# A change to a kernel

A Trainium2 kernel in Tile for eight cores. Each change is traced through the code before it is run; then its result is given, and at the end why.

## The inputs

From the reference program:

~~~python
D_MODEL = 2048
BATCH = 1
SEQ = 256
DEPTH = 2
CHUNK = 64
N_EVEN = (DEPTH + 1) // 2
N_ODD = DEPTH // 2
D_A = D_MODEL // 2
A_HEADS = 8
A_HEAD_DIM = D_A // A_HEADS
CONV_W = 4
LRU_C = 8.0
D_B = D_MODEL // 2
B_GROUPS = 8
B_GROUP_DIM = D_B // B_GROUPS
B_BLOCK = 128
C_HEADS = 8
C_HEAD_DIM = (D_MODEL // 2) // C_HEADS
D_C = C_HEADS * C_HEAD_DIM
SB_QBLOCK = 128
D_D = D_MODEL // 2
POOL_WINDOWS = (2, 4, 8, 16)
D_GROUPS = len(POOL_WINDOWS)
D_GROUP_DIM = D_D // D_GROUPS
D_FF = -(-8 * D_MODEL // (3 * 256)) * 256
ALPHA = (2 * DEPTH) ** 0.25
BETA = (8 * DEPTH) ** -0.25
EPS = 1e-5
kernel_name = "hybrid_rglru_gmlp_stickbreak_pool_deepnorm"
_first_inputs = setup_float32
_narrow_inputs = setup_float32
~~~

The reference program's inputs, by name, type and shape, before any split over the cores:

~~~text
x: bfloat16 [1, 256, 2048]
c: bfloat16 [1, 2048]
ada_w: bfloat16 [2, 2048, 12288]
ada_b: bfloat16 [2, 12288]
norm_g: bfloat16 [2, 2, 2048]
norm_b: bfloat16 [2, 2, 2048]
ffn_w_gate: bfloat16 [2, 2048, 5632]
ffn_w_up: bfloat16 [2, 2048, 5632]
ffn_w_down: bfloat16 [2, 5632, 2048]
ab_w_in: bfloat16 [1, 2048, 4096]
ab_conv_w: bfloat16 [1, 4, 1024]
ab_conv_b: bfloat16 [1, 1024]
ab_w_r: bfloat16 [1, 8, 128, 128]
ab_b_r: bfloat16 [1, 8, 128]
ab_w_i: bfloat16 [1, 8, 128, 128]
ab_b_i: bfloat16 [1, 8, 128]
ab_lambda: bfloat16 [1, 1024]
ab_vnorm_g: bfloat16 [1, 1024]
ab_vnorm_b: bfloat16 [1, 1024]
ab_w_s: bfloat16 [1, 8, 128, 128]
ab_b_s: bfloat16 [1, 8, 128]
ab_w_out: bfloat16 [1, 2048, 2048]
cd_w_in: bfloat16 [1, 2048, 4096]
cd_w_pool: bfloat16 [1, 4, 256, 256]
cd_pool_scale: bfloat16 [1, 1024]
cd_w_out: bfloat16 [1, 2048, 2048]
~~~

## The kernel

This version passes the check below. Parts that the changes do not touch are left out, as marked.

~~~python
from concourse import mybir
import concourse.bass as bass
from concourse.masks import make_identity
BF = mybir.dt.bfloat16
F32 = mybir.dt.float32
ACT = mybir.ActivationFunctionType
OP = mybir.AluOpType
AX = mybir.AxisListType
ALL = ("core_a", "core_b", "hbm")
G8 = [list(range(8))]
ALPHA = 4 ** 0.25
EPS = 1e-5
def input_shard_spec():
    return {
# ... lines 15 to 19 left out
        "cd_w_out": (None, None, ALL),
        "ab_w_r": (None, ALL, None, None),
        "ab_w_i": (None, ALL, None, None),
        "ab_b_r": (None, ALL, None),
        "ab_b_i": (None, ALL, None),
        "ab_lambda": (None, ALL),
        "ab_conv_w": (None, None, ALL),
        "ab_conv_b": (None, ALL),
        "ab_vnorm_g": (None, ALL),
        "ab_vnorm_b": (None, ALL),
        "ab_w_s": (None, ALL, None, None),
        "ab_b_s": (None, ALL, None),
        "norm_g": (None, None, ALL),
        "norm_b": (None, None, ALL),
# ... lines 34 to 40 stand in the diff
    with (
        tc.sbuf_pool(name="const", bufs=1) as cp,
        tc.sbuf_pool(name="wts", bufs=1) as wp,
        tc.sbuf_pool(name="acts", bufs=1) as ap,
        tc.sbuf_pool(name="scr", bufs=2) as sp,
        tc.psum_pool(name="mm", bufs=6) as pm,
        tc.psum_pool(name="aux", bufs=2) as pa,
        tc.manual_schedule(engines={mybir.EngineType.SP, mybir.EngineType.PE, mybir.EngineType.DVE, mybir.EngineType.Activation}),
    ):
        body(tc, nc, pid, ins, outs[0], cp, wp, ap, sp, pm, pa)
def body(tc, nc, pid, ins, out, cp, wp, ap, sp, pm, pa):
    V, S, T, P, SY = nc.vector, nc.scalar, nc.tensor, nc.gpsimd, nc.sync
    def mm():
        return pm.tile([128, 512], F32, name="mm")
    def aux(dt=F32):
        return pa.tile([128, 512 if dt == F32 else 1024], dt, name="aux", tag="aux")
    hist = []
    small = []
    def load(dst, src):
        i = SY.dma_start(out=dst, in_=src)
# ... lines 61 to 67 stand in the diff
                mybir.DependencyInfo(mybir.DependencyClass.Sync, mybir.DependencyReason.DATA),
                reason="keep few loads in flight")
        hist.append(i)
    def load_ada(l, t):
        v = ins["ada_w"][l].rearrange("(p k) (t n) -> p k t n", p=128, t=6)
        ts = []
        for h in range(2):
            t_ = wp.tile([128, 8, 256], BF, name="ada", bufs=6)
            for j in range(2):
                load(t_[:, 4 * j:4 * j + 4, :], v[:, 8 * h + 4 * j:8 * h + 4 * j + 4, t, bass.ds(pid * 256, 256)])
            ts.append(t_)
        return ts
    def load_wout(name):
        v = ins[name][0].rearrange("(k p) n -> p k n", p=128)
        ts = []
        for h in range(4):
            t_ = wp.tile([128, 4, 256], BF, name="wout", bufs=4)
            load(t_[:], v[:, 4 * h:4 * h + 4, :])
            ts.append(t_)
        return ts
    def load_gu(l):
        res = []
        for a, (c0, n) in enumerate(((0, 384), (384, 320))):
            res.append([[], []])
            for c in range(4):
                for h, nm in enumerate(("ffn_w_gate", "ffn_w_up")):
                    t_ = wp.tile([128, 4, n], BF, name=f"gu{a}", bufs=8)
                    load(t_[:], ins[nm][l].rearrange("(k p) n -> p k n", p=128)[:, 4 * c:4 * c + 4, c0:c0 + n])
                    res[-1][h].append(t_)
        return res
    wd5 = wp.tile([128, 2048], BF, name="wd5")
    def load_wd(l):
        ws = []
        for k in range(6):
            n = 128 if k < 5 else 64
            t_ = wp.tile([128, 2048], BF, name="wd", bufs=5) if k < 5 else wd5
            for h in range(2):
                load(t_[0:n, h * 1024:(h + 1) * 1024], ins["ffn_w_down"][l][k * 128:k * 128 + n, h * 1024:(h + 1) * 1024])
            ws.append(t_)
        return ws
# ... lines 108 to 110 left out
    S.dma_start(out=cc16[:], in_=ins["c"][0].rearrange("(p k) -> p k", p=128))
    xo = cp.tile([128, 2, 256], BF, name="xo")
    S.dma_start(out=xo[:], in_=ins["x"][0].rearrange("(t p) d -> p t d", p=128)[:, :, bass.ds(pid * 256, 256)])
    lamc = cp.tile([128, 1], BF, name="lamc")
    S.dma_start(out=lamc[:], in_=ins["ab_lambda"].rearrange("a p -> p a"))
    rowsa = cp.tile([128, 128], BF, name="rowsa")
    V.memset(rowsa[:], 0.0)
    rows = cp.tile([128, 128], BF, name="rows")
    V.memset(rows[:], 0.0)
    adab = ins["ada_b"].rearrange("l (t r) -> (l t) r", t=6)
    for j in range(2):
        S.dma_start(out=rowsa[12 * j:12 * j + 12, :], in_=adab[:, bass.ds(pid * 256 + j * 128, 128)])
    wri = cp.tile([128, 2, 128], BF, name="wri")
    wsr = cp.tile([128, 128], BF, name="wsr")
    small.extend((
        (rows[R_VG:R_VG + 1, :], ins["ab_vnorm_g"][:, :]),
        (rows[R_VB:R_VB + 1, :], ins["ab_vnorm_b"][:, :]),
        (rows[R_BS:R_BS + 1, :], ins["ab_b_s"][0]),
        (rows[R_NG:R_NG + 8, :], ins["norm_g"].rearrange("a b (j n) -> (a b j) n", j=2)),
        (rows[R_NB:R_NB + 8, :], ins["norm_b"].rearrange("a b (j n) -> (a b j) n", j=2)),
        (rows[R_PS:R_PS + 8, :], ins["cd_pool_scale"].rearrange("a (e n) -> (a e) n", e=8)),
        (rows[R_CW:R_CW + 4, :], ins["ab_conv_w"][0]),
        (rows[R_BR:R_BR + 1, :], ins["ab_b_r"][0]),
        (rows[R_BI:R_BI + 1, :], ins["ab_b_i"][0]),
        (rows[R_CB:R_CB + 1, :], ins["ab_conv_b"][:, :]),
        (wri[:, 0, :], ins["ab_w_r"][0, 0]),
        (wri[:, 1, :], ins["ab_w_i"][0, 0]),
        (wsr[:], ins["ab_w_s"][0, 0]),
    ))
    ada_t = {}
    for t in range(2):
        ada_t[0, t] = load_ada(0, t)
    QORD = (3, 0, 1, 2)
    v = ins["ab_w_in"][0].rearrange("(k p) n -> p k n", p=128)
    win0 = wp.tile([128, 2, 4096], BF, name="win")
    for q in QORD:
        for h in range(2):
            c0 = q * 1024 + h * 512
            load(win0[:, :, c0:c0 + 512], v[:, :, c0:c0 + 512])
    ada_t[0, 2] = load_ada(0, 2)
    wout = load_wout("ab_w_out")
    ada_t[0, 3] = load_ada(0, 3)
    ada_t[0, 4] = load_ada(0, 4)
    gu0 = load_gu(0)
    wd0 = load_wd(0)
    ada_t[0, 5] = load_ada(0, 5)
    ada_t[1, 0] = load_ada(1, 0)
    ada_t[1, 1] = load_ada(1, 1)
    idb = cp.tile([128, 128], BF, name="idb")
    V.tensor_copy(out=idb[:], in_=idf[:])
    th = sp.tile([128, 16], F32, name="thc", bufs=1)
    S.activation(out=th[:], in_=cc16[:], func=ACT.Tanh, scale=0.5)
    V.tensor_scalar(out=th[:], in0=th[:], scalar1=0.5, scalar2=0.5, op0=OP.mult, op1=OP.add)
    csil = cp.tile([128, 16], BF, name="csil")
    V.tensor_tensor(out=csil[:], in0=th[:], in1=cc16[:], op=OP.mult)
    la = cp.tile([128, 1], F32, name="la")
    S.activation(out=la[:], in_=lamc[:], func=ACT.Softplus, scale=-1.0)
    onf = cp.tile([128, 128], F32, name="onf")
    V.memset(onf[:], 1.0)
    warm = cp.tile([128, 1], F32, name="warm")
    S.activation(out=warm[:], in_=onf[:, 0:1], func=ACT.Gelu_apprx_tanh)
    onb = cp.tile([128, 1], BF, name="onb")
    V.memset(onb[:], 1.0)
    nhalf = cp.tile([128, 2], F32, name="nhalf")
    V.memset(nhalf[:], -0.5)
    px = aux(BF)
    for j in range(2):
        for t in range(2):
            T.transpose(px[:, j * 256 + t * 128: j * 256 + t * 128 + 128], xo[:, t, j * 128:(j + 1) * 128], idb[:])
    ax = ap.tile([128, 2, 256], F32, name="ax", bufs=1)
    V.tensor_scalar(out=ax[:].rearrange("p a b -> p (a b)"), in0=px[:, 0:512], scalar1=ALPHA, scalar2=None, op0=OP.mult)
    adav = cp.tile([128, 2, 6, 2], F32, name="adav")
    def ada(l, t):
        aw = ada_t[l, t]
        pz = aux()
        r0 = 6 * l + t
        T.matmul(pz[:, 0:2], lhsT=rowsa[:], rhs=idb[:, r0:r0 + 13:12], start=True, stop=True)
        for k in range(16):
            for j in range(2):
                T.matmul(pz[:, j:j + 1], lhsT=aw[k // 8][:, k % 8, j * 128:(j + 1) * 128], rhs=csil[:, k:k + 1],
                         start=False, stop=True, skip_group_check=True)
        V.tensor_copy(out=adav[:, l, t, :], in_=pz[:, 0:2])
    def ng(l, s):
        return con["vecs"][:, R_NG + 4 * l + 2 * s:R_NG + 4 * l + 2 * s + 2]
    def nb(l, s):
        return con["vecs"][:, R_NB + 4 * l + 2 * s:R_NB + 4 * l + 2 * s + 2]
    def make_G(l, s):
        la_, t0 = (l, 3) if s == 0 else (l + 1, 0)
        gv = cp.tile([128, 3, 2], F32, name=f"gv{l}{s}")
        V.scalar_tensor_tensor(out=gv[:, 0, :], in0=adav[:, la_, t0 + 1, :], scalar=1.0, in1=ng(l, s), op0=OP.add, op1=OP.mult)
        V.scalar_tensor_tensor(out=gv[:, 1, :], in0=adav[:, la_, t0 + 1, :], scalar=1.0, in1=nb(l, s), op0=OP.add, op1=OP.mult)
        V.tensor_tensor(out=gv[:, 1, :], in0=gv[:, 1, :], in1=adav[:, la_, t0, :], op=OP.add)
        V.tensor_scalar(out=gv[:, 2, :], in0=gv[:, 0, :], scalar1=-1.0, scalar2=None, op0=OP.mult)
        return gv
    def gate1p(l, t):
        g = cp.tile([128, 2], F32, name=f"g1p{l}{t}")
        V.tensor_scalar(out=g[:], in0=adav[:, l, t, :], scalar1=1.0, scalar2=None, op0=OP.add)
        return g
    con = {}
    def consts1():
        pv = aux(BF)
        T.transpose(pv[:, 0:128], rows[:], idb[:])
        vecs = cp.tile([128, 128], F32, name="vecs")
        V.tensor_copy(out=vecs[:], in_=pv[:, 0:128])
        pbc = aux()
        for i, r in enumerate((R_VG, R_VB, R_BS)):
            T.matmul(pbc[:, i * 128:(i + 1) * 128], lhsT=idb[:, r:r + 1].broadcast_to([128, 128]), rhs=rows[:], start=True, stop=True)
        vgb = cp.tile([128, 2, 128], BF, name="vgb")
        V.tensor_copy(out=vgb[:].rearrange("p a b -> p (a b)"), in_=pbc[:, 0:256])
        bsb = cp.tile([128, 128], F32, name="bsb")
        V.tensor_copy(out=bsb[:], in_=pbc[:, 256:384])
        pw = aux(BF)
        T.transpose(pw[:, 0:128], wsr[:], idb[:])
        wst = cp.tile([128, 128], BF, name="wst")
        V.tensor_copy(out=wst[:], in_=pw[:, 0:128])
        V.memset(wst[64:128, 0:64], 0.0)
        con.update(vecs=vecs, vgb=vgb, bsb=bsb, wst=wst)
    def consts2():
        vecs = con["vecs"]
        Kp = cp.tile([128, 2], F32, name="Kp")
        V.tensor_scalar(out=Kp[:, 0:1], in0=la[:], scalar1=4.0, scalar2=None, op0=OP.mult)
        V.tensor_scalar(out=Kp[:, 1:2], in0=la[:], scalar1=-4.0, scalar2=None, op0=OP.mult)
        hb = cp.tile([128, 2], F32, name="hb")
        V.tensor_scalar(out=hb[:], in0=vecs[:, R_BR:R_BR + 2], scalar1=0.5, scalar2=None, op0=OP.mult)
        cdg = cp.tile([128, 4, 128], BF, name="cdg")
        for j in range(4):
            V.tensor_scalar(out=cdg[:, j, :], in0=idb[:], scalar1=vecs[:, R_CW + j:R_CW + j + 1], scalar2=None, op0=OP.mult)
        ngb = cp.tile([128, 2, 8], F32, name="ngb")
        V.tensor_scalar(out=ngb[:, 0, :], in0=vecs[:, R_NG:R_NG + 8], scalar1=ALPHA, scalar2=None, op0=OP.mult)
        V.tensor_scalar(out=ngb[:, 1, :], in0=vecs[:, R_NB:R_NB + 8], scalar1=ALPHA, scalar2=None, op0=OP.mult)
        con.update(Kp=Kp, hb=hb, cdg=cdg, ngb=ngb)
    ada(0, 0)
    ada(0, 1)
    sc1 = cp.tile([128, 2], F32, name="sc1")
    V.tensor_scalar(out=sc1[:], in0=adav[:, 0, 1, :], scalar1=1.0, scalar2=None, op0=OP.add)
    hT = ap.tile([128, 2, 256], BF, name="hT", tag="mb", bufs=1)
# ... lines 247 to 253 stand in the diff
    for b in (0, 2):
# ... lines 255 to 261 stand in the diff
    P.memset(act5[64:128, :], 0.0)
    P.memset(wd5[64:128, :], 0.0)
    def stats_finish(rcv, n):
        tot = sp.tile([128, 4], F32, name="tot")
        V.tensor_reduce(out=tot[:], in_=rcv[:].rearrange("p r s -> p s r"), axis=AX.X, op=OP.add)
        mrs = sp.tile([128, 6], F32, name="mrs")
        V.tensor_scalar(out=mrs[:, 0:4], in0=tot[:], scalar1=1.0 / n, scalar2=None, op0=OP.mult)
        m2 = sp.tile([128, 2], F32, name="m2")
        V.tensor_tensor(out=m2[:], in0=mrs[:, 0:2], in1=mrs[:, 0:2], op=OP.mult)
        V.tensor_tensor(out=m2[:], in0=mrs[:, 2:4], in1=m2[:], op=OP.subtract)
        V.tensor_scalar(out=m2[:], in0=m2[:], scalar1=0.0, scalar2=EPS, op0=OP.max, op1=OP.add)
        P.tensor_tensor(out=mrs[:, 4:6], in0=m2[:], in1=nhalf[:], op=OP.pow)
        return mrs
    def residual_bufs():
# ... lines 276 to 282 stand in the diff
        for j in range(2):
            V.tensor_copy(out=snd[:, j, 256:257], in_=gv[:, 2, j:j + 1])
            V.tensor_copy(out=snd[:, j, 257:258], in_=gv[:, 1, j:j + 1])
        for j in range(2):
            V.scalar_tensor_tensor(out=r[:, j, :], in0=prs(j), scalar=g1p[:, j:j + 1], in1=ax[:, j, :], op0=OP.mult, op1=OP.add)
# ... lines 288 to 293 stand in the diff
        st = ap.tile([128, 4], F32, name="st", bufs=2)
        pst = aux()
        for j in range(2):
            V.tensor_copy(out=rb[:, 0, j, :], in_=r[:, j, :])
            S.activation(out=rb[:, 1, j, :], in_=r[:, j, :], func=ACT.Square)
        for q in range(2):
            for t in range(2):
                for j in range(2):
                    T.matmul(pst[:, 2 * q + t:2 * q + t + 1], lhsT=rb[:, q, j, t * 128:(t + 1) * 128], rhs=onb[:, 0:1],
                             start=j == 0, stop=j == 1)
        V.tensor_copy(out=st[:], in_=pst[:, 0:4])
        i_ = cc.remote_dma_broadcast_einops(ste[:], st[:], remote_sem=sem, repeat="R p f -> S p R f")
        cc.wait_inc(sem, i_, acquire=[ste[:]])
    def stats_bcast(ste):
        mrs = stats_finish(ste, 2048)
        dg = sp.tile([128, 4, 128], F32, name="dg", bufs=1)
        for q, c in enumerate((0, 1, 4, 5)):
            V.tensor_scalar(out=dg[:, q, :], in0=idf[:], scalar1=mrs[:, c:c + 1], scalar2=None, op0=OP.mult)
        pb = aux()
        T.matmul(pb[:], lhsT=onf[:], rhs=dg[:].rearrange("p a b -> p (a b)"), start=True, stop=True)
        mb = ap.tile([128, 2, 256], F32, name="mb", tag="mb", bufs=1)
        V.tensor_copy(out=mb[:, 0, :], in_=pb[:, 0:256])
        S.activation(out=mb[:, 1, :], in_=pb[:, 256:512], func=ACT.Copy)
        return mb
    def next_ax(r, mb, l, s):
        ax = ap.tile([128, 2, 256], F32, name="ax", bufs=1)
        V.tensor_tensor(out=ax[:], in0=r[:], in1=mb[:, 0:1, :].broadcast_to([128, 2, 256]), op=OP.subtract)
        V.tensor_tensor(out=ax[:], in0=ax[:], in1=mb[:, 1:2, :].broadcast_to([128, 2, 256]), op=OP.mult)
        for j in range(2):
            c = 4 * l + 2 * s + j
            V.tensor_scalar(out=ax[:, j, :], in0=ax[:, j, :], scalar1=ngb[:, 0, c:c + 1], scalar2=ngb[:, 1, c:c + 1],
                            op0=OP.mult, op1=OP.add)
        return ax
    def ln_tile(ps, mb, a=0, b=128, shift=0):
        z1 = sp.tile([128, 256], F32, name="z1", bufs=2)
        V.scalar_tensor_tensor(out=z1[a:b, :], in0=mb[a:b, 0, :], scalar=ps[a:b, 256:257], in1=ps[a:b, 0:256], op0=OP.mult, op1=OP.add)
        z2 = sp.tile([128, 256], F32, name="z2", bufs=2)
        V.tensor_tensor(out=z2[a - shift:b - shift, :], in0=z1[a:b, :], in1=mb[a:b, 1, :], op=OP.mult)
        return z2
    def half_k(pt, w, rcv, j):
        for R in range(8):
            T.matmul(pt[:, 0:258], lhsT=w(2 * R + j), rhs=rcv[:, j, R, :], start=(j == 0 and R == 0), stop=(j == 1 and R == 7))
    def ffn_hidden(rcv, ste, gu):
        act = ap.tile([128, 5, 256], BF, name="act", bufs=1)
        gl = ap.tile([128, 16, 128], BF, name="gl", tag="gl", bufs=1)
        def wsl(h, m):
            return lambda k: gu[m // 3][h][k // 4][:, k % 4, (m % 3) * 128:(m % 3) * 128 + 128]
        def epilogue(m, pg, pu, mb):
            bc = sp.tile([128, 2], F32, name="bc", bufs=3)
            S.activation(out=bc[:, 0:1], in_=pg[:, 257:258], func=ACT.Copy)
            S.activation(out=bc[:, 1:2], in_=pu[:, 257:258], func=ACT.Copy)
            zg = ln_tile(pg, mb)
            sg = sp.tile([128, 256], F32, name="sg", bufs=1)
            S.activation(out=sg[:], in_=zg[:], func=ACT.Silu, bias=bc[:, 0:1])
            zu = ln_tile(pu, mb)
            V.scalar_tensor_tensor(out=act[:, m, :], in0=zu[:], scalar=bc[:, 1:2], in1=sg[:], op0=OP.add, op1=OP.mult)
        first = [mm() for _ in range(6)]
        for c in range(4):
            for i in range(6):
                w = wsl(i % 2, i // 2)
                for k in range(4 * c, 4 * c + 4):
                    T.matmul(first[i][:, 0:258], lhsT=w(k), rhs=rcv[:, k % 2, k // 2, :], start=k == 0, stop=k == 15)
            if c == 1:
                mb = stats_bcast(ste)
        for m in range(3):
            epilogue(m, first[2 * m], first[2 * m + 1], mb)
        for c in range(4):
            for h in range(2):
                V.tensor_copy(out=gl[:, 4 * c:4 * c + 4, h * 64:(h + 1) * 64], in_=gu[1][h][c][:, :, 256:320])
        for m in range(3, 5):
            pts = [mm(), mm()]
            for h in range(2):
                for j in range(2):
                    half_k(pts[h], wsl(h, m), rcv, j)
            epilogue(m, pts[0], pts[1], mb)
        pt = mm()
        for j in range(2):
            half_k(pt, lambda k: gl[:, k, :], rcv, j)
        bc = sp.tile([128, 2], F32, name="bc", bufs=3)
        S.activation(out=bc[0:64, 0:1], in_=pt[0:64, 257:258], func=ACT.Copy)
        S.activation(out=bc[0:64, 1:2], in_=pt[64:128, 257:258], func=ACT.Copy)
        zg = ln_tile(pt, mb, 0, 64)
        sg = sp.tile([128, 256], F32, name="sg", bufs=1)
        S.activation(out=sg[0:64, :], in_=zg[0:64, :], func=ACT.Silu, bias=bc[0:64, 0:1])
        zu = ln_tile(pt, mb, 64, 128, 64)
        V.scalar_tensor_tensor(out=act5[0:64, :], in0=zu[0:64, :], scalar=bc[0:64, 1:2], in1=sg[0:64, :], op0=OP.add, op1=OP.mult)
        return act, mb
    def ffn_bufs():
# ... lines 382 to 388 stand in the diff
                         start=k == 0, stop=k == 5)
        def evac(pd, j, s_):
            if s_ % 2 == 0:
                V.tensor_copy(out=snd2[:, j, s_, :], in_=pd[:, 0:256])
            else:
                S.activation(out=snd2[:, j, s_, :], in_=pd[:, 0:256], func=ACT.Copy)
        for j in range(2):
            s0 = 0
            if j == 0:
                s0 = 5
                pds = [mm() for _ in range(s0)]
                for s_ in range(s0):
                    part(pds[s_], 2 * s_, range(5))
                for s_ in range(s0):
                    part(pds[s_], 2 * s_, (5,))
                    evac(pds[s_], 0, s_)
            for s_ in range(s0, 8):
                pd = mm()
                part(pd, 2 * s_ + j, range(6))
# ... lines 408 to 414 stand in the diff
                T.matmul(pr[:, 0:256], lhsT=idb[:], rhs=rc2[:, j, R, :], start=R == 0, stop=R == 7)
            return pr[:, 0:256]
        return prs
    def out_proj(yev, qs, wks):
        pts = [mm(), mm()]
        for i, q in enumerate(qs):
            for j in range(2):
                for R in range(8):
                    T.matmul(pts[j][:, 0:256], lhsT=wks(q, R, j), rhs=yev[q][:, R, :], start=i == 0 and R == 0, stop=i == 1 and R == 7)
        return lambda j: pts[j][:, 0:256]
    def zin(i):
        return zr[i // 2][:, i % 2]
# ... lines 427 to 433 stand in the diff
                ps = mm()
                for h in range(2):
# ... lines 436 to 448 stand in the diff
                consts2()
        vecs, vgb, bsb, wst, Kp, hb, cdg, ngb = (con[n] for n in ("vecs", "vgb", "bsb", "wst", "Kp", "hb", "cdg", "ngb"))
        pvb = mm()
        for t in range(2):
            for R in range(8):
                T.matmul(pvb[:, t * 128:(t + 1) * 128], lhsT=zin(0)[:, R, t * 128:(t + 1) * 128], rhs=idb[:], start=R == 0, stop=R == 7)
        vg = ap.tile([128, 2, 128], F32, name="vg")
        vst = ap.tile([128, 4], F32, name="vst")
        for t in range(2):
            S.activation(out=vg[:, t, :], in_=pvb[:, t * 128:(t + 1) * 128], func=ACT.Gelu_apprx_tanh, accum_out=vst[:, t:t + 1])
        for t in range(2):
# ... lines 460 to 467 stand in the diff
        xap = ap.tile([128, 260], BF, name="xap", tag="mg")
        V.memset(xap[:, 0:4], 0.0)
        V.tensor_copy(out=xap[:, 4:260], in_=pxa[:, 0:256])
        pcv = aux()
        for j in range(4):
            T.matmul(pcv[:, 0:256], lhsT=cdg[:, j, :], rhs=xap[:, 1 + j:257 + j], start=j == 0, stop=j == 3)
        xc = ap.tile([128, 256], BF, name="xc")
        V.tensor_scalar(out=xc[:], in0=pcv[:, 0:256], scalar1=vecs[:, R_CB:R_CB + 1], scalar2=None, op0=OP.add)
        pri = aux()
        for q in range(2):
            T.matmul(pri[:, q * 256:(q + 1) * 256], lhsT=wri[:, q, :], rhs=xc[:], start=True, stop=True)
        tri = ap.tile([128, 2, 256], F32, name="tri", tag="ma")
        for q in range(2):
            S.activation(out=tri[:, q, :], in_=pri[:, q * 256:(q + 1) * 256], func=ACT.Tanh, scale=0.5, bias=hb[:, q:q + 1])
        av = sp.tile([128, 256], F32, name="av", bufs=1)
        S.activation(out=av[:], in_=tri[:, 0, :], func=ACT.Exp, scale=Kp[:, 1:2], bias=Kp[:, 1:2])
        Tt = ap.tile([128, 256], F32, name="Tt", tag="mc")
        S.activation(out=Tt[:], in_=tri[:, 0, :], func=ACT.Tanh, scale=Kp[:, 0:1], bias=Kp[:, 0:1])
        qd = sp.tile([128, 256], F32, name="qd", bufs=1)
        V.tensor_tensor(out=qd[:], in0=av[:], in1=av[:], op=OP.mult)
        V.scalar_tensor_tensor(out=qd[:], in0=qd[:], scalar=1.0, in1=Tt[:], op0=OP.add, op1=OP.mult)
        S.activation(out=qd[:], in_=qd[:], func=ACT.Sqrt, scale=0.25)
        ix = sp.tile([128, 256], F32, name="ix", bufs=1)
        V.scalar_tensor_tensor(out=ix[:], in0=tri[:, 1, :], scalar=1.0, in1=xc[:], op0=OP.add, op1=OP.mult)
        pga, pub = mm(), mm()
        for i, pt in ((2, pga), (3, pub)):
            for R in range(8):
                T.matmul(pt[:, 0:256], lhsT=idb[:], rhs=zin(i)[:, R, :], start=R == 0, stop=R == 7)
        gga = ap.tile([128, 256], F32, name="gga", tag="md")
        S.activation(out=gga[:], in_=pga[:, 0:256], func=ACT.Gelu_apprx_tanh)
        gub = ap.tile([128, 256], F32, name="gub", tag="me")
        S.activation(out=gub[:], in_=pub[:, 0:256], func=ACT.Gelu_apprx_tanh)
        mrs = stats_finish(vse, 1024)
        vn = ap.tile([128, 2, 128], BF, name="vn")
        for t in range(2):
            V.tensor_scalar(out=vn[:, t, :], in0=vg[:, t, :], scalar1=mrs[:, t:t + 1], scalar2=mrs[:, 4 + t:5 + t],
                            op0=OP.subtract, op1=OP.mult)
        V.tensor_tensor(out=vn[:], in0=vn[:], in1=vgb[:, 0:1, :].broadcast_to([128, 2, 128]), op=OP.mult)
        V.tensor_tensor(out=vn[:], in0=vn[:], in1=vgb[:, 1:2, :].broadcast_to([128, 2, 128]), op=OP.add)
        psv = aux()
        for t in range(2):
            T.matmul(psv[:, t * 128:(t + 1) * 128], lhsT=vn[:, t, :], rhs=wst[:], start=True, stop=True)
        V.tensor_tensor(out=ix[:], in0=ix[:], in1=qd[:], op=OP.mult)
        hs = sp.tile([128, 256], F32, name="hs", bufs=1)
        V.tensor_tensor_scan(out=hs[:], data0=av[:], data1=ix[:], initial=0.0, op0=OP.mult, op1=OP.add)
        V.tensor_tensor(out=ycol[:, 0, :], in0=hs[:], in1=gga[:], op=OP.mult)
        sv = sp.tile([128, 2, 128], F32, name="sv", tag="qd", bufs=1)
        V.tensor_tensor(out=sv[:], in0=psv[:, 0:256].rearrange("p (a b) -> p a b", a=2),
# ... lines 516 to 531 stand in the diff
    wsel = cp.tile([128, 1], F32, name="wsel")
    V.tensor_copy(out=wsel[:], in_=wtab[:, bass.ds(pid, 1)])
    tms = sp.tile([128, 256], F32, name="tms", tag="z1", bufs=2)
    P.iota(tms[:], pattern=[[1, 256]], base=0, channel_multiplier=-1, allow_small_or_imprecise_dtypes=True)
    icn = sp.tile([128, 256], F32, name="icn", tag="z2", bufs=2)
    P.iota(icn[:], pattern=[[1, 256]], base=1, channel_multiplier=0, allow_small_or_imprecise_dtypes=True)
    V.tensor_scalar(out=icn[:], in0=icn[:], scalar1=wsel[:, 0:1], scalar2=None, op0=OP.min)
    V.reciprocal(out=icn[:], in_=icn[:])
    bge = sp.tile([128, 256], F32, name="bge", tag="z2", bufs=2)
    V.tensor_scalar(out=bge[:], in0=tms[:], scalar1=0.0, scalar2=None, op0=OP.is_ge)
    V.scalar_tensor_tensor(out=bge[:], in0=tms[:], scalar=wsel[:, 0:1], in1=bge[:], op0=OP.is_lt, op1=OP.mult)
    band = cp.tile([128, 384], BF, name="band")
    bnf = sp.tile([128, 256], F32, name="bnf", tag="z1", bufs=2)
    V.tensor_tensor(out=bnf[:], in0=bge[:], in1=icn[:], op=OP.mult)
    V.tensor_tensor(out=band[:, 0:128], in0=bnf[:, 0:128], in1=idf[:], op=OP.subtract)
# ... lines 547 to 560 stand in the diff
    def between0():
        res["ax"] = next_ax(r, mb, 0, 0)
        for l, t in ((0, 5), (1, 0), (1, 1)):
# ... lines 564 to 573 stand in the diff
    wd1 = load_wd(1)
    ada_t[1, 5] = load_ada(1, 5)
    def zw(q):
        return lambda k: win1[:, k, q * 128:(q + 1) * 128]
    rcv0, ste0 = rcv, ste
    ycol = ap.tile([128, 2, 256], BF, name="ycol", bufs=2)
    yev = ap.tile([128, 2, 8, 256], BF, name="yev", tag="ev8", bufs=4)
    rcv, ste = residual_bufs()
    with tc.collective(replica_groups=G8, shared_outs=[yev[:], rcv[:], ste[:]], sems=5) as cc:
# ... lines 583 to 634 stand in the diff
        T.matmul(ppl[:, 128:256], lhsT=pvt[:, 0, 1, :], rhs=band[:, 256:384], start=False, stop=True)
# ... lines 636 to 642 stand in the diff
        T.matmul(pav[:, 128:256], lhsT=pvt[:, 1, 1, :], rhs=wT[:, 256:384], start=False, stop=True)
# ... lines 644 to 657 stand in the diff
        r = residual_norm(cc, cc.sems[2:5], prs, ax, g1p, gv10, rcv, ste)
    snd2, rc2 = ffn_bufs()
    act, mb = ffn_hidden(rcv, ste, gu1)
    res = {}
# ... lines 662 to 681 stand in the diff
            po = mm()
            for j in range(2):
                T.transpose(po[:, j * 128:j * 128 + 128], r[:, j, t * 128:(t + 1) * 128], idf[:])
            sq = sp.tile([128, 256], F32, name="sq", tag="z1", bufs=2)
            S.activation(out=sq[:], in_=po[:, 0:256], func=ACT.Square, accum_out=st[:, 2 + t:3 + t])
            V.tensor_reduce(out=st[:, t:t + 1], in_=po[:, 0:256], axis=AX.X, op=OP.add)
            res[t] = po
        i_ = cc.remote_dma_broadcast_einops(ste[:], st[:], remote_sem=cc.sems[2], repeat="R p f -> S p R f")
        cc.wait_inc(cc.sems[2], i_, acquire=[ste[:]])
        for t in range(2):
            V.tensor_tensor(out=rg[:, t, :], in0=res[t][:, 0:256], in1=gb[:, 0, :], op=OP.mult)
        mrs = stats_finish(ste, 2048)
        nm = sp.tile([128, 2], F32, name="nm")
        V.scalar_tensor_tensor(out=nm[:], in0=mrs[:, 0:2], scalar=-1.0, in1=mrs[:, 4:6], op0=OP.mult, op1=OP.mult)
        ot = ap.tile([128, 2, 256], BF, name="ot", tag="me")
        for t in range(2):
            z1 = sp.tile([128, 256], F32, name="z1", bufs=2)
            V.scalar_tensor_tensor(out=z1[:], in0=gb[:, 0, :], scalar=nm[:, t:t + 1], in1=gb[:, 1, :], op0=OP.mult, op1=OP.add)
            V.scalar_tensor_tensor(out=ot[:, t, :], in0=rg[:, t, :], scalar=mrs[:, 4 + t:5 + t], in1=z1[:], op0=OP.mult, op1=OP.add)
            i_ = cc.remote_dma_broadcast_einops(oev[:, t], ot[:, t], remote_sem=cc.sems[3 + t], repeat="R p f -> S p R f")
            cc.wait_inc(cc.sems[3 + t], i_, acquire=[oev[:, t]])
        for t in range(2):
            SY.dma_start(out=out[0, t * 128:(t + 1) * 128, :].rearrange("p (r n) -> p r n", r=8), in_=oev[:, t])
~~~

## The check

Each version is built for the chip and then run in the instruction-level simulator with its race detector on. The run must end, and the outputs must be finite and agree with the reference within bounds. A version can fail by a data race, a semaphore race, a deadlock, NaN or inf, wrong values, a read of memory that it has not written, or a refusal by the build. The simulator fills memory that was never written with NaN and refuses most reads of bytes that still belong to an earlier tile. Tile gives a tile its slot at its first write; tiles of one tag take their slots in the order in which the code first writes them, while other ready work may be reordered; a deadlock over slots is found when the kernel is built.

## Change 1, to the kernel above

~~~diff
--- before.py
+++ after.py
@@ -34,7 +34,6 @@
     }
 R_VG, R_VB, R_BS = 0, 32, 64
 R_ADA, R_NG, R_NB, R_PS, R_CW, R_BR, R_BI, R_LAM, R_CB = 1, 33, 41, 65, 73, 77, 78, 79, 80
-MEMKEEP = 4
 def kernel(tc, ins, outs):
     nc = tc.nc
     pid = nc.partition_id()
@@ -61,7 +60,10 @@
         if len(hist) > 2 and small:
             SY.dma_start(out=small[0][0], in_=small[0][1])
             small.pop(0)
-        keep = MEMKEEP if len(hist) > 20 else 8
+        n = 1
+        for d in dst.shape:
+            n *= d
+        keep = 8 if len(hist) <= 20 else 3 if n > 170000 else 4
         if len(hist) >= keep:
             tc.add_manual_dep(
                 i.ins, hist[-keep].ins.name,
@@ -247,7 +249,7 @@
     for j in range(2):
         V.tensor_scalar(out=hT[:, j, :], in0=px[:, j * 256:(j + 1) * 256], scalar1=sc1[:, j:j + 1],
                         scalar2=adav[:, 0, 0, j:j + 1], op0=OP.mult, op1=OP.add)
-    zs = [ap.tile([128, 2, 8, 256], BF, name="zs", tag="ev8", bufs=4) for _ in range(2)]
+    zs = [wp.tile([128, 8, 256], BF, name="zs", tag="wd", bufs=5) for _ in range(4)]
     zr = [ap.tile([128, 2, 8, 256], BF, name="zr", tag="ev8", bufs=4) for _ in range(2)]
     mneg = cp.tile([128, 3, 128], BF, name="mneg")
     P.memset(mneg[:], 0.0)
@@ -255,7 +257,7 @@
         P.affine_select(out=mneg[:, b, :], in_=mneg[:, b, :], pattern=[[1, 128]], compare_op=OP.is_gt, fill=-1e30,
                         base=0, channel_multiplier=-1)
     nu = cp.tile([128, 2, 128], F32, name="nu")
-    P.memset(nu[:], -1.0)
+    P.memset(nu[:], -(128.0 ** 0.5))
     P.affine_select(out=nu[:, 0, :], in_=nu[:, 0, :], pattern=[[-1, 128]], compare_op=OP.is_ge, fill=0.0,
                     base=0, channel_multiplier=1)
     act5 = cp.tile([128, 256], BF, name="act5")
@@ -276,7 +278,7 @@
         rcv = ap.tile([128, 2, 8, 258], BF, name="rcv", tag="ev8", bufs=4)
         ste = ap.tile([128, 8, 4], F32, name="ste", bufs=2)
         return rcv, ste
-    def residual_norm(cc, sems, prs, ax, g1p, gv, rcv, ste):
+    def residual_norm(cc, sems, prs, ax, g1p, gv, rcv, ste, between=lambda: None):
         r = ap.tile([128, 2, 256], F32, name="r", bufs=1)
         snd = ap.tile([128, 2, 258], BF, name="snd", bufs=2)
         rb = ap.tile([128, 2, 2, 256], BF, name="rbf", bufs=1)
@@ -288,6 +290,8 @@
             S.activation(out=snd[:, j, 0:256], in_=r[:, j, :], func=ACT.Copy, scale=gv[:, 0, j:j + 1])
             i_ = cc.remote_dma_broadcast_einops(rcv[:, j], snd[:, j], remote_sem=sems[j], repeat="R p f -> S p R f")
             cc.wait_inc(sems[j], i_, acquire=[rcv[:, j]])
+            if j == 0:
+                between()
         stats_send(cc, sems[2], r, rb, ste)
         return r
     def stats_send(cc, sem, r, rb, ste):
@@ -382,7 +386,7 @@
         snd2 = ap.tile([128, 2, 8, 256], BF, name="snd2", tag="ev8", bufs=4)
         rc2 = ap.tile([128, 2, 8, 256], BF, name="rc2", tag="ev8", bufs=4)
         return snd2, rc2
-    def ffn_down(cc, sems, act, wd, snd2, rc2, between):
+    def ffn_down(cc, sems, act, wd, snd2, rc2, mid):
         def part(pd, dt_, ks):
             for k in ks:
                 T.matmul(pd[:, 0:256], lhsT=wd[k][:, dt_ * 128:(dt_ + 1) * 128], rhs=act[:, k, :] if k < 5 else act5[:],
@@ -408,7 +412,8 @@
                 evac(pd, j, s_)
             i_ = cc.remote_dma_broadcast_einops(rc2[:, j], snd2[:, j], remote_sem=sems[j], rearrange="R p S f -> S p R f")
             cc.wait_inc(sems[j], i_, acquire=[rc2[:, j]])
-        between()
+            if j == 0:
+                mid()
         def prs(j):
             pr = mm()
             for R in range(8):
@@ -427,7 +432,8 @@
     vse = ap.tile([128, 8, 4], F32, name="vse")
     ycol = ap.tile([128, 2, 256], BF, name="ycol", bufs=2)
     yev = [ap.tile([128, 8, 256], BF, name="yev0", tag=g, bufs=1) for g in ("gl", "wp")]
-    with tc.collective(replica_groups=G8, shared_outs=[zr[0][:], zr[1][:], vse[:], yev[0][:], yev[1][:]], sems=7) as cc:
+    rcv, ste = residual_bufs()
+    with tc.collective(replica_groups=G8, shared_outs=[zr[0][:], zr[1][:], vse[:], yev[0][:], yev[1][:], rcv[:], ste[:]], sems=8) as cc:
         for i, q in enumerate(QORD):
             a, b = i // 2, i % 2
             for s2 in range(4):
@@ -436,13 +442,16 @@
                     c0 = q * 1024 + (2 * s2 + h) * 128
                     for j in range(2):
                         T.matmul(ps[:, h * 256:(h + 1) * 256], lhsT=win0[:, j, c0:c0 + 128], rhs=hT[:, j, :], start=j == 0, stop=j == 1)
-                dst = zs[a][:, b, 2 * s2:2 * s2 + 2, :].rearrange("p a b -> p (a b)")
+                dst = zs[i][:, 2 * s2:2 * s2 + 2, :].rearrange("p a b -> p (a b)")
                 if s2 % 2 == 0:
                     V.tensor_copy(out=dst, in_=ps[:])
                 else:
                     S.activation(out=dst, in_=ps[:], func=ACT.Copy)
-            i_ = cc.remote_dma_broadcast_einops(zr[a][:, b], zs[a][:, b], remote_sem=cc.sems[i], rearrange="R p S f -> S p R f")
-            cc.wait_inc(cc.sems[i], i_, acquire=[zr[a][:, b]])
+            i_ = cc.remote_dma_broadcast_einops(zr[a][:, b], zs[i][:], remote_sem=cc.sems[min(i, 2)], rearrange="R p S f -> S p R f")
+            if i < 2:
+                cc.wait_inc(cc.sems[i], i_, acquire=[zr[a][:, b]])
+            elif i == 3:
+                cc.wait_inc(cc.sems[2], 2 * i_, acquire=[zr[a][:]])
             if i == 1:
                 consts1()
             if i == 2:
@@ -460,8 +469,8 @@
             vsq = sp.tile([128, 128], F32, name="vsq", bufs=1)
             V.scalar_tensor_tensor(out=vsq[:], in0=vg[:, t, :], scalar=1.0, in1=vg[:, t, :], op0=OP.mult, op1=OP.mult,
                                    accum_out=vst[:, 2 + t:3 + t])
-        i_ = cc.remote_dma_broadcast_einops(vse[:], vst[:], remote_sem=cc.sems[4], repeat="R p f -> S p R f")
-        cc.wait_inc(cc.sems[4], i_, acquire=[vse[:]])
+        i_ = cc.remote_dma_broadcast_einops(vse[:], vst[:], remote_sem=cc.sems[3], repeat="R p f -> S p R f")
+        cc.wait_inc(cc.sems[3], i_, acquire=[vse[:]])
         pxa = mm()
         for R in range(8):
             T.matmul(pxa[:, 0:256], lhsT=idb[:], rhs=zin(1)[:, R, :], start=R == 0, stop=R == 7)
@@ -516,16 +525,14 @@
                         in1=bsb[:].unsqueeze(1).broadcast_to([128, 2, 128]), op=OP.add)
         V.tensor_tensor(out=ycol[:, 1, :], in0=sv[:].rearrange("p a b -> p (a b)"), in1=gub[:], op=OP.mult)
         for q in (0, 1):
-            i_ = cc.remote_dma_broadcast_einops(yev[q][:], ycol[:, q, :], remote_sem=cc.sems[5 + q], repeat="R p f -> S p R f")
-            cc.wait_inc(cc.sems[5 + q], i_, acquire=[yev[q][:]])
-    rcv, ste = residual_bufs()
-    with tc.collective(replica_groups=G8, shared_outs=[rcv[:], ste[:]], sems=3) as cc:
+            i_ = cc.remote_dma_broadcast_einops(yev[q][:], ycol[:, q, :], remote_sem=cc.sems[4], repeat="R p f -> S p R f")
+        cc.wait_inc(cc.sems[4], 2 * i_, acquire=[yev[0][:], yev[1][:]])
         for t in range(2, 5):
             ada(0, t)
         gv00 = make_G(0, 0)
         g1p = gate1p(0, 2)
         prs = out_proj(yev, (0, 1), lambda q, R, j: wout[2 * q + R // 4][:, R % 4, j * 128:(j + 1) * 128])
-        r = residual_norm(cc, cc.sems, prs, ax, g1p, gv00, rcv, ste)
+        r = residual_norm(cc, cc.sems[5:8], prs, ax, g1p, gv00, rcv, ste)
     wtab = cp.tile([128, 8], F32, name="wtab")
     for g in range(4):
         P.memset(wtab[:, 2 * g:2 * g + 2], float(2 << g))
@@ -547,14 +554,14 @@
     V.tensor_copy(out=band[:, 128:256], in_=bnf[:, 128:256])
     V.tensor_tensor(out=bnf[:, 0:128], in0=bge[:, 0:128], in1=icn[:, 128:256], op=OP.mult)
     V.tensor_tensor(out=band[:, 256:384], in0=bnf[:, 0:128], in1=idf[:], op=OP.subtract)
+    wout1 = load_wout("cd_w_out")
+    wpool = ap.tile([128, 4, 2, 256], BF, name="wpool", tag="wp", bufs=1)
+    load(wpool[:], ins["cd_w_pool"][0].rearrange("g (a p) e -> p g a e", p=128))
     win1 = wp.tile([128, 16, 512], BF, name="win1", tag="win")
     v = ins["cd_w_in"][0].rearrange("(k p) (t n) -> p k t n", p=128, t=4)
     for q in (1, 0, 3, 2):
         for h in range(4):
             load(win1[:, 4 * h:4 * h + 4, q * 128:(q + 1) * 128], v[:, 4 * h:4 * h + 4, q, bass.ds(pid * 128, 128)])
-    wout1 = load_wout("cd_w_out")
-    wpool = ap.tile([128, 4, 2, 256], BF, name="wpool", tag="wp", bufs=1)
-    load(wpool[:], ins["cd_w_pool"][0].rearrange("g (a p) e -> p g a e", p=128))
     snd2, rc2 = ffn_bufs()
     act, mb = ffn_hidden(rcv, ste, gu0)
     res = {}
@@ -564,10 +571,33 @@
             ada(l, t)
         res["gv"] = make_G(0, 1)
         res["g1p"] = gate1p(0, 5)
+    wf = ap.tile([128, 8, 256], BF, name="wf", tag="gl", bufs=1)
+    wgt = {}
+    def fold_t(g):
+        wgt[g] = sp.tile([128, 2, 2, 128], BF, name="wgt", bufs=2)
+        pt = aux(BF)
+        for e in range(2):
+            for a in range(2):
+                T.transpose(pt[:, e * 256 + a * 128:e * 256 + a * 128 + 128], wpool[:, g, a, e * 128:(e + 1) * 128], idb[:])
+        for e in range(2):
+            V.tensor_scalar(out=wgt[g][:, e].rearrange("p a b -> p (a b)"), in0=pt[:, e * 256:(e + 1) * 256],
+                            scalar1=vecs[:, R_PS + 2 * g + e:R_PS + 2 * g + e + 1], scalar2=None, op0=OP.mult)
+    def fold_m(g):
+        pt = mm()
+        for a in range(2):
+            for e in range(2):
+                T.matmul(pt[:, a * 256:(a + 1) * 256], lhsT=wgt[g][:, e, a, :], rhs=wout1[2 + g // 2][:, (2 * g + e) % 4, :], start=e == 0, stop=e == 1)
+        S.activation(out=wf[:, 2 * g:2 * g + 2, :].rearrange("p a b -> p (a b)"), in_=pt[:], func=ACT.Copy)
+    def fold():
+        fold_t(0)
+        for g in range(4):
+            if g < 3:
+                fold_t(g + 1)
+            fold_m(g)
     rcv, ste = residual_bufs()
     with tc.collective(replica_groups=G8, shared_outs=[rc2[:], rcv[:], ste[:]], sems=5) as cc:
         prs = ffn_down(cc, cc.sems[0:2], act, wd0, snd2, rc2, between0)
-        r = residual_norm(cc, cc.sems[2:5], prs, res["ax"], res["g1p"], res["gv"], rcv, ste)
+        r = residual_norm(cc, cc.sems[2:5], prs, res["ax"], res["g1p"], res["gv"], rcv, ste, fold)
     for t in range(2, 5):
         ada_t[1, t] = load_ada(1, t)
     gu1 = load_gu(1)
@@ -583,52 +613,40 @@
         zz = mm()
         T.matmul(zz[:, 0:384], lhsT=idb[:], rhs=mneg[:].rearrange("p a b -> p (a b)"), start=True, stop=True)
         pk, pq, pp, pvv = mm(), mm(), mm(), mm()
-        for j in range(2):
-            for pt, q in ((pk, 1), (pq, 0), (pp, 3), (pvv, 2)):
-                half_k(pt, zw(q), rcv0, j)
+        for pt, q, j in ((pk, 1, 0), (pq, 0, 0), (pp, 3, 0), (pvv, 2, 0), (pk, 1, 1), (pq, 0, 1)):
+            half_k(pt, zw(q), rcv0, j)
         mb = stats_bcast(ste0)
-        def finish(ps, scale, dt, name):
+        half_k(pp, zw(3), rcv0, 1)
+        half_k(pvv, zw(2), rcv0, 1)
+        ada(1, 2)
+        ada(1, 3)
+        def finish(ps, name):
+            bc = sp.tile([128, 1], F32, name="bz", bufs=4)
+            S.activation(out=bc[:], in_=ps[:, 257:258], func=ACT.Copy)
             z = ln_tile(ps, mb)
-            o = ap.tile([128, 256], dt, name=name)
-            V.tensor_scalar(out=o[:], in0=z[:], scalar1=ps[:, 257:258], scalar2=scale, op0=OP.add, op1=OP.mult)
+            o = ap.tile([128, 256], BF, name=name)
+            S.activation(out=o[:], in_=z[:], func=ACT.Identity, bias=bc[:])
             return o
-        kT = finish(pk, 1.0, BF, "kT")
-        qT = finish(pq, 128 ** -0.5, BF, "qT")
-        wf = ap.tile([128, 8, 256], BF, name="wf", tag="gl", bufs=1)
-        wgt = {}
-        def fold_t(g):
-            wgt[g] = sp.tile([128, 2, 2, 128], BF, name="wgt", bufs=2)
-            pt = aux(BF)
-            for e in range(2):
-                for a in range(2):
-                    T.transpose(pt[:, e * 256 + a * 128:e * 256 + a * 128 + 128], wpool[:, g, a, e * 128:(e + 1) * 128], idb[:])
-            for e in range(2):
-                V.tensor_scalar(out=wgt[g][:, e].rearrange("p a b -> p (a b)"), in0=pt[:, e * 256:(e + 1) * 256],
-                                scalar1=vecs[:, R_PS + 2 * g + e:R_PS + 2 * g + e + 1], scalar2=None, op0=OP.mult)
-        def fold_m(g):
-            pt = mm()
-            for a in range(2):
-                for e in range(2):
-                    T.matmul(pt[:, a * 256:(a + 1) * 256], lhsT=wgt[g][:, e, a, :], rhs=wout1[2 + g // 2][:, (2 * g + e) % 4, :], start=e == 0, stop=e == 1)
-            S.activation(out=wf[:, 2 * g:2 * g + 2, :].rearrange("p a b -> p (a b)"), in_=pt[:], func=ACT.Copy)
         pvt = ap.tile([128, 2, 2, 128], BF, name="pvt")
         def to_tok(i, src):
             ptr = aux(BF)
             for t in range(2):
                 T.transpose(ptr[:, t * 128:t * 128 + 128], src[:, t * 128:(t + 1) * 128], idb[:])
             V.tensor_copy(out=pvt[:, i].rearrange("p b c -> p (b c)"), in_=ptr[:, 0:256])
-        kT = finish(pk, 1.0, BF, "kT")
-        qT = finish(pq, 128 ** -0.5, BF, "qT")
+        sc = 128 ** -0.5
+        kT = finish(pk, "kT")
+        qT = finish(pq, "qT")
         T.matmul(zz[:, 0:256], lhsT=kT[:, 0:128], rhs=qT[:], start=False, stop=True, skip_group_check=True)
         T.matmul(zz[:, 256:384], lhsT=kT[:, 128:256], rhs=qT[:, 128:256], start=False, stop=True, skip_group_check=True)
         spm = ap.tile([128, 384], F32, name="spm")
-        S.activation(out=spm[:], in_=zz[:, 0:384], func=ACT.Softplus)
-        to_tok(0, finish(pp, 1.0, BF, "pT"))
+        S.activation(out=spm[:], in_=zz[:, 0:384], func=ACT.Softplus, scale=sc)
+        to_tok(0, finish(pp, "pT"))
         T.matmul(zz[:, 0:256], lhsT=nu[:, 0, :], rhs=spm[:, 0:256], start=False, stop=True, skip_group_check=True)
         T.matmul(zz[:, 128:256], lhsT=nu[:, 1, :], rhs=spm[:, 256:384], start=False, stop=True, skip_group_check=True)
         T.matmul(zz[:, 256:384], lhsT=nu[:, 0, :], rhs=spm[:, 256:384], start=False, stop=True, skip_group_check=True)
+        to_tok(1, finish(pvv, "vT"))
         wT = ap.tile([128, 384], BF, name="wT", tag="me")
-        S.activation(out=wT[:], in_=zz[:, 0:384], func=ACT.Exp)
+        S.activation(out=wT[:], in_=zz[:, 0:384], func=ACT.Exp, scale=sc)
         ppl = mm()
         T.matmul(ppl[:, 0:128], lhsT=pvt[:, 0, 0, :], rhs=band[:, 0:128], start=True, stop=True)
         T.matmul(ppl[:, 128:256], lhsT=pvt[:, 0, 0, :], rhs=band[:, 128:256], start=True, stop=False)
@@ -636,7 +654,6 @@
         V.tensor_copy(out=ycol[:, 1, :], in_=ppl[:, 0:256])
         i_ = cc.remote_dma_broadcast_einops(yev[:, 1], ycol[:, 1, :], remote_sem=cc.sems[1], repeat="R p f -> S p R f")
         cc.wait_inc(cc.sems[1], i_, acquire=[yev[:, 1]])
-        to_tok(1, finish(pvv, 1.0, BF, "vT"))
         pav = mm()
         T.matmul(pav[:, 0:128], lhsT=pvt[:, 1, 0, :], rhs=wT[:, 0:128], start=True, stop=True)
         T.matmul(pav[:, 128:256], lhsT=pvt[:, 1, 0, :], rhs=wT[:, 128:256], start=True, stop=False)
@@ -644,14 +661,8 @@
         V.tensor_copy(out=ycol[:, 0, :], in_=pav[:, 0:256])
         i_ = cc.remote_dma_broadcast_einops(yev[:, 0], ycol[:, 0, :], remote_sem=cc.sems[0], repeat="R p f -> S p R f")
         cc.wait_inc(cc.sems[0], i_, acquire=[yev[:, 0]])
-        fold_t(0)
-        for g in range(4):
-            if g < 3:
-                fold_t(g + 1)
-            fold_m(g)
+        ada(1, 4)
         ax = next_ax(r, mb, 0, 1)
-        for t in range(2, 5):
-            ada(1, t)
         gv10 = make_G(1, 0)
         g1p = gate1p(1, 2)
         prs = out_proj([yev[:, 0], yev[:, 1]], (1, 0), lambda q, R, j: wf[:, R, j * 128:(j + 1) * 128] if q else wout1[R // 4][:, R % 4, j * 128:(j + 1) * 128])
@@ -662,20 +673,22 @@
     def between1():
         res["ax"] = next_ax(r, mb, 1, 0)
         ada(1, 5)
+        pgb = aux()
+        for i, c in enumerate((R_NG + 6, R_NG + 7, R_NB + 6, R_NB + 7)):
+            T.matmul(pgb[:, i * 128:(i + 1) * 128], lhsT=idb[:, c:c + 1].broadcast_to([128, 128]), rhs=rows[:], start=True, stop=True)
+        gb = ap.tile([128, 2, 256], F32, name="gb", tag="ma")
+        S.activation(out=gb[:].rearrange("p a b -> p (a b)"), in_=pgb[:], func=ACT.Copy)
+        res["gb"] = gb
+        res["g1p"] = gate1p(1, 5)
     ste = ap.tile([128, 8, 4], F32, name="ste", bufs=2)
     oev = ap.tile([128, 2, 8, 256], BF, name="oev", tag="ev8", bufs=4)
     with tc.collective(replica_groups=G8, shared_outs=[rc2[:], ste[:], oev[:]], sems=5) as cc:
         prs = ffn_down(cc, cc.sems[0:2], act, wd1, snd2, rc2, between1)
         ax = res["ax"]
-        g1p = gate1p(1, 5)
+        g1p, gb = res["g1p"], res["gb"]
         r = ap.tile([128, 2, 256], F32, name="r", bufs=1)
         for j in range(2):
             V.scalar_tensor_tensor(out=r[:, j, :], in0=prs(j), scalar=g1p[:, j:j + 1], in1=ax[:, j, :], op0=OP.mult, op1=OP.add)
-        pgb = aux()
-        for i, c in enumerate((R_NG + 6, R_NG + 7, R_NB + 6, R_NB + 7)):
-            T.matmul(pgb[:, i * 128:(i + 1) * 128], lhsT=idb[:, c:c + 1].broadcast_to([128, 128]), rhs=rows[:], start=True, stop=True)
-        gb = ap.tile([128, 2, 256], F32, name="gb", tag="ma")
-        S.activation(out=gb[:].rearrange("p a b -> p (a b)"), in_=pgb[:], func=ACT.Copy)
         st = ap.tile([128, 4], F32, name="st", bufs=2)
         rg = ap.tile([128, 2, 256], F32, name="rg", tag="ax", bufs=1)
         for t in range(2):
~~~

### Trace

1. Hunks in order.
 - MEMKEEP goes; `load` picks `keep` as 8, 3 or 4 from the element count.
 - `zs`: two `ap` tiles of tag "ev8" become four `wp.tile([128, 8, 256], ..., tag="wd", bufs=5)`.
 - `nu` is filled with -(128**0.5).
 - `residual_norm` gains `between`, called after j == 0. `ffn_down` calls `mid` after j == 0 instead of after the loop.
 - First collective: `rcv`, `ste` join it, sems=8. Inputs i = 2, 3 share sems[2]; stats use sems[3]; both y broadcasts use sems[4]; the norm uses sems[5:8]. The second `with` goes.
 - `wout1` and `wpool` loads move before `win1`.
 - `fold` (tiles `wf`, `wgt`) moves to layer 0's tail.
 - Attention: half_k order, `finish` on the Activation engine, scale `sc` in Softplus and Exp, `ada(1, 2..4)` spread out.
 - Final part: `gb` and `g1p` are built in `between1`.

2. Load throttle. A `wd` half is 128 × 1024 = 131072 elements, so keep 4. A `win0` half is 128 × 2 × 512 = 131072. A `gu0` piece is 128 × 4 × 384 = 196608, so keep 3. `hist[-keep]` exists because `len(hist) >= keep` guards it. The edges always run from an older load to a newer one, so this chain alone has no cycle.

3. `zs` under tag "wd". Which other tiles use that tag? `load_wd` has `t_ = wp.tile([128, 2048], BF, name="wd", bufs=5) if k < 5 else wd5`. Is a name the default tag here? `win0` has name="win" and `win1` has tag="win" in the same pool to reuse it, and "ada", "wout" and "gu{a}" each carry their own bufs under the variable `t_`, so the name serves as the tag. Sizes match: 2048 × 2 = 4096 bytes and 8 × 256 × 2 = 4096 bytes.

4. Order of first writes on tag "wd". `wd0 = load_wd(0)` stands after `gu0 = load_gu(0)`, far above the `hT` code. It runs k = 0..5; k = 0..4 take new "wd" tiles and k = 5 takes `wd5`. Each tile is written on the spot by `load(t_[0:n, ...])`. That is five tiles on five slots. The `zs` tiles are created later and first written later still, in the first collective by `V.tensor_copy(out=dst, in_=ps[:])` with `dst = zs[i][:, 2 * s2:2 * s2 + 2, :]`. So the sequence is wd0[0..4], zs[0..3], then the five of `load_wd(1)`.
 - First trip, i = 0, s2 = 0: `zs[0]` is the sixth tile and needs the slot of a released wd0 tile.
 - Middle trip, i = 1: `zs[1]` needs a slot of that tag too.
 - Last trip, i = 3: `zs[3]` needs one as well.

5. When is a wd0 tile released? Its only reader is `part` in `ffn_down`: `lhsT=wd[k][:, dt_ * 128:(dt_ + 1) * 128], rhs=act[:, k, :]`. That call is `ffn_down(cc, cc.sems[0:2], act, wd0, ...)`. `act` comes from `ffn_hidden(rcv, ste, gu0)`, whose matmuls read `rcv`. `rcv` arrives from the broadcast in `residual_norm` under the first collective, fed by `out_proj(yev, ...)`, fed by `ycol`, fed by `zin(i)` over `zr`, and `zr` is filled by `remote_dma_broadcast_einops(zr[a][:, b], zs[i][:], ...)`. So release of wd0[0] needs `zs[0]` to have been written, and `zs[0]` cannot be written before that release.

6. Can the cycle be avoided by taking the zs slots first? The wd0 loads come first in the code, and tiles of one tag are first written in code order. Could a sixth slot exist? bufs=5 is given both for `wd` and for `zs`. Could the wd0 loads be held back until zs is done? That would put zs ahead of wd0 on the tag, against code order; no edge in `load` does it either, as its edges join loads only. The cycle stands on every schedule.

7. The old code put `zs` in "ev8" with bufs=4: zs 2 and zr 2 fill four slots, and rcv came after their release. The new "ev8" order begins with zr0, zr1, rcv: three live tiles at first, so that tag is relieved.

8. Semaphores in the first collective. i = 2 and i = 3 both raise sems[2]; the one wait is `cc.wait_inc(cc.sems[2], 2 * i_, acquire=[zr[a][:]])` with a = 1, the full count of both broadcasts. A wait for both cannot be met by one alone. sems[4] likewise waits `2 * i_` for both yev tiles. Indices 0..4 and 5..7 fit sems=8.

9. The moved loads. `wout1` reuses tag "wout" after `out_proj` of layer 0 has read the four `wout` tiles, and `wpool` reuses "wp" after yev[1]. Both readers stand earlier in code, and their operands were loaded earlier on SP.

10. `fold` in layer 0: `vecs` is unpacked in `body` before it runs, and `wout1` and `wpool` are loaded above it. `wf` takes tag "gl" after layer 0's `gl`, whose readers are in `ffn_hidden`; layer 1's `gl` follows `out_proj`'s reading of `wf`. `fold_t(g + 1)` before `fold_m(g)` keeps two `wgt` tiles live on bufs=2.

11. Attention numbers. zz now holds unscaled scores; spm = Softplus(sc·zz); nu adds -128**0.5 times sums of spm; Exp with scale sc gives exp(sc·score - sum), as sc · 128**0.5 = 1. The mask -1e30 times 0.088 remains far below any exponent range. `finish` copies the column 257 bias to SBUF by `bc` before use, with four "bz" slots for four calls.

12. `between1` fills `res["gb"]` and `res["g1p"]`, and `ffn_down` calls it at j == 0, before `g1p, gb = res["g1p"], res["gb"]`. `between0` fills its names by the same route.

13. Weighing: only tag "wd" fails. Nine tiles are needed before any of the first five can be released, with five slots, independent of timing. The slot cycle is met when the kernel is built, ahead of any simulated value. The forecast is a deadlock between zs waiting for wd0 slots and wd0 waiting for the FFN that depends on zs.

Verdict before the run: it deadlocks (chance of passing: 4 in 100).

### Result

The version deadlocked.

~~~text
concourse.bass_interp.DeadlockException: Deadlock detected!
Tile mm_435 (needed by I-436, InstMatmult from kernel.py::444) is waiting for a slot of tag 'mm' (without tag= or offset=, a tile's tag is its name) of pool 'mm' (bufs=6); all of that tag's slots are held by mm_397, mm_403, mm_409, mm_415, mm_423, mm_429.
Tile zs_368 (needed by I-408, InstActivation from kernel.py::449) is waiting for a slot of tag 'wd' of pool 'wts' (bufs=5); all of that tag's slots are held by wd_233, wd_236, wd_239, wd_242, wd_245.
Tile ada_250 (needed by I-251, InstDMACopy from kernel.py::59) is waiting for a slot of tag 'ada' (without tag= or offset=, a tile's tag is its name) of pool 'wts' (bufs=6); all of that tag's slots are held by ada_175, ada_178, ada_189, ada_192, ada_195, ada_198.
If the tiles on a line above must be live at the same time, raise bufs= for their tag or give some of them another tag.
Core 0, ins I-252, InstDMACopy from kernel.py::59 deadlocked waiting for instruction I-251, InstDMACopy from kernel.py::59 to start in instruction I-252
Core 0, ins I-254, InstDMACopy from kernel.py::59 deadlocked waiting for instruction I-252, InstDMACopy from kernel.py::59 to start in instruction I-254
Core 0, ins I-258, InstDMACopy from kernel.py::59 deadlocked waiting for instruction I-257, InstDMACopy from kernels/kernel.p
~~~

## Trying a fix

Steps 4 to 6 found this: zs_368, needed by I-408, waits for tag 'wd', whose five slots wd_233 to wd_245 are the load_wd(0) tiles. The order must reverse: zs first, wd0 afterwards. Moving the three following load_ada calls too preserves the SP order.

~~~diff
--- before.py
+++ after.py
@@ -155,8 +155,4 @@
     ada_t[0, 4] = load_ada(0, 4)
     gu0 = load_gu(0)
-    wd0 = load_wd(0)
-    ada_t[0, 5] = load_ada(0, 5)
-    ada_t[1, 0] = load_ada(1, 0)
-    ada_t[1, 1] = load_ada(1, 1)
     idb = cp.tile([128, 128], BF, name="idb")
     V.tensor_copy(out=idb[:], in_=idf[:])
@@ -534,4 +530,8 @@
         prs = out_proj(yev, (0, 1), lambda q, R, j: wout[2 * q + R // 4][:, R % 4, j * 128:(j + 1) * 128])
         r = residual_norm(cc, cc.sems[5:8], prs, ax, g1p, gv00, rcv, ste)
+    wd0 = load_wd(0)
+    ada_t[0, 5] = load_ada(0, 5)
+    ada_t[1, 0] = load_ada(1, 0)
+    ada_t[1, 1] = load_ada(1, 1)
     wtab = cp.tile([128, 8], F32, name="wtab")
     for g in range(4):
~~~

The four zs tiles take free slots; wd0 takes the fifth and then those the broadcasts have finished reading. No zs write depends on wd0. The sequence of load calls, and so its throttle edges, is unchanged, and the 13 small loads still ride on the first 16. The ada tiles moved are first read in between0. What remains is a fault the build never reached, in the shared semaphores or the early rcv. Chance of passing: 85 in 100.

The patched version passed the check.

The run confirms that `zs` gets its slots and that no second fault followed; the patched version was not run on a chip. The patch cures the fault and keeps the whole change. It gives up loading `wd0` independently of the projection: four of its five 'wd' tiles now wait for the broadcasts of `zs`. The load calls keep their sequence. Directly below the projection loop would be another place for them. `load_wd(1)` already stands after `ffn_down` has read `wd0`.

## Why change 1 failed

A tile gets its slot at its first write, in code order within one tag, as stated with the check; moving the line that creates `zs` would decide nothing. The earlier kernel was protected because `zs` sat on "ev8" with `zr`, four tiles on four slots, and shared nothing with the weights that wait for the FFN.

On a chip. The build stops while the instructions are being ordered, so no program exists and nothing reaches a chip.

The trace in hindsight. The forecast was right, and steps 4 to 6 decided it. Step 3's guess that a name serves as the tag is settled by the message, which says that a tile without tag= takes its name. Step 2 is incomplete: "A `gu0` piece is 128 × 4 × 384 = 196608, so keep 3" holds for eight of sixteen; the 320-column pieces are 163840 and take keep 4. Step 1 says that `keep` comes from the element count, but the value 8 comes from `len(hist) <= 20`. Step 9's "their operands were loaded earlier on SP" holds for `wout` only, since `yev[1]` arrives by a broadcast. None of this touches the verdict. The trace named no second fault. Its checks of semaphores, `fold`, attention scaling and `between1` are borne out only by the patched version, which keeps those lines.

To carry over. When a tile is moved onto another tag, list that tag's first writes in code order against its bufs. Then, for each first write that finds every slot taken, check that the accesses that must finish before a slot is freed do not depend, directly or through other tiles, on that write.
